# A change to a kernel

A Trainium2 kernel in raw Bass. Each change is traced through the code before it is run; then its result is given, and at the end why.

## The inputs

From the reference program:

~~~python
D_MODEL = 1024
BATCH = 1
SEQ = 256
DEPTH = 2
CHUNK = 64
D_MIX = D_MODEL
D_POOL = D_MIX // 2
POOL_WINDOWS = (2, 4, 8, 16)
N_POOL_GROUPS = len(POOL_WINDOWS)
POOL_GROUP = D_POOL // N_POOL_GROUPS
D_MLSTM = D_MIX - D_POOL
N_MLSTM_HEADS = 4
MLSTM_HEAD_DIM = D_MLSTM // N_MLSTM_HEADS
CONV_WIDTH = 4
D_IN = D_POOL + 4 * D_MLSTM + 2 * N_MLSTM_HEADS
D_FF_DENSE = ((8 * D_MODEL // 3 + 127) // 128) * 128
N_EXPERTS = 8
TOP_K = 2
D_FF_EXPERT = 7 * D_MODEL // 2
N_DENSE_LAYERS = (DEPTH + 1) // 2
N_MOE_LAYERS = DEPTH // 2
ALPHA = (2 * DEPTH) ** 0.25
BETA = (8 * DEPTH) ** -0.25
LN_EPS = 1e-5
kernel_name = "hybrid_pool_mlstm_moe_deepnorm"
_drawn_inputs = setup_inputs
def setup_inputs(seed: int = 0) -> dict:
    key = jax.random.key(seed)
    ks = jax.random.split(key, 24)
    f32 = jnp.float32
    H = N_MLSTM_HEADS
    nrm = lambda k, shape, scale: jax.random.normal(k, shape, f32) * scale
    x = nrm(ks[0], (BATCH, SEQ, D_MODEL), 1.0)
    w_in = nrm(ks[1], (DEPTH, D_MODEL, D_IN), D_MODEL ** -0.5)
    gate_bias0 = jnp.concatenate([jnp.zeros((H,), f32), jnp.linspace(3.0, 6.0, H, dtype=f32)])
    b_gates = gate_bias0[None, :] + nrm(ks[2], (DEPTH, 2 * H), 0.1)
    conv_w = nrm(ks[3], (DEPTH, CONV_WIDTH, 2 * D_MLSTM), CONV_WIDTH ** -0.5)
    conv_b = nrm(ks[4], (DEPTH, 2 * D_MLSTM), 0.02)
    pool_w = nrm(ks[5], (DEPTH, N_POOL_GROUPS, POOL_GROUP, POOL_GROUP), POOL_GROUP ** -0.5)
    pool_scale = 1.0 + nrm(ks[6], (DEPTH, D_POOL), 0.1)
    mlstm_g = 1.0 + nrm(ks[7], (DEPTH, D_MLSTM), 0.1)
    w_out = nrm(ks[8], (DEPTH, D_MIX, D_MODEL), BETA * D_MIX ** -0.5)
    ln1_g = 1.0 + nrm(ks[9], (DEPTH, D_MODEL), 0.05)
    ln1_b = nrm(ks[10], (DEPTH, D_MODEL), 0.02)
    ln2_g = 1.0 + nrm(ks[11], (DEPTH, D_MODEL), 0.05)
    ln2_b = nrm(ks[12], (DEPTH, D_MODEL), 0.02)
    wg_dense = nrm(ks[13], (N_DENSE_LAYERS, D_MODEL, D_FF_DENSE), D_MODEL ** -0.5)
    wu_dense = nrm(ks[14], (N_DENSE_LAYERS, D_MODEL, D_FF_DENSE), D_MODEL ** -0.5)
    wd_dense = nrm(ks[15], (N_DENSE_LAYERS, D_FF_DENSE, D_MODEL), BETA * D_FF_DENSE ** -0.5)
    w_router = nrm(ks[16], (N_MOE_LAYERS, D_MODEL, N_EXPERTS), D_MODEL ** -0.5)
    b_router = nrm(ks[17], (N_MOE_LAYERS, N_EXPERTS), 0.01)
    wg_exp = nrm(ks[18], (N_MOE_LAYERS, N_EXPERTS, D_MODEL, D_FF_EXPERT), D_MODEL ** -0.5)
    wu_exp = nrm(ks[19], (N_MOE_LAYERS, N_EXPERTS, D_MODEL, D_FF_EXPERT), D_MODEL ** -0.5)
    wd_exp = nrm(ks[20], (N_MOE_LAYERS, N_EXPERTS, D_FF_EXPERT, D_MODEL), BETA * D_FF_EXPERT ** -0.5)
    return {"x": x, "w_in": w_in, "b_gates": b_gates, "conv_w": conv_w, "conv_b": conv_b,
            "pool_w": pool_w, "pool_scale": pool_scale, "mlstm_g": mlstm_g, "w_out": w_out,
            "ln1_g": ln1_g, "ln1_b": ln1_b, "ln2_g": ln2_g, "ln2_b": ln2_b,
            "wg_dense": wg_dense, "wu_dense": wu_dense, "wd_dense": wd_dense,
            "w_router": w_router, "b_router": b_router,
            "wg_exp": wg_exp, "wu_exp": wu_exp, "wd_exp": wd_exp}
def setup_inputs(seed=0):
    import zlib
    import numpy as np
    out = dict(_drawn_inputs(seed))
    spreads = {}
    factors = {'conv_b': 8.0, 'b_router': 18.616}
    for name, (base, spread) in spreads.items():
        noise = np.random.default_rng([zlib.crc32(name.encode()), seed]).standard_normal(out[name].shape)
        drawn = base * np.exp(spread * noise) if base else spread * noise
        out[name] = __import__('jax').numpy.asarray(drawn.astype(out[name].dtype))
    for name, factor in factors.items():
        out[name] = (out[name] * factor).astype(out[name].dtype)
    return out
~~~

## The kernel

This version passes the check below. Parts that the changes do not touch are left out, as marked.

~~~python
from contextlib import ExitStack
import numpy as np
import concourse.bass as bass
from concourse import mybir
F32 = mybir.dt.float32
F32R = mybir.dt.float32r
I32 = mybir.dt.int32
ALU = mybir.AluOpType
ACT = mybir.ActivationFunctionType
AX_X = mybir.AxisListType.X
P = 128
T = 256
TT = T // P
D = 1024
DK = D // P
HALF = 512
LAYERS = 2
HEADS = 4
DH = 128
GROUPS = 4
# ... lines 21 to 27 left out
E = 8
# ... lines 29 to 36 left out
ALPHA = (2 * LAYERS) ** 0.25
# ... lines 38 to 116 left out
    slot, use, before, times = {}, {}, {}, [0] * (RING + 4)
# ... lines 118 to 127 left out
C_ID, C_TRI, C_ONES = 0, 128, 256
# ... lines 129 to 139 left out
class Steps:
    def __init__(self, eng, sem, base=0):
        self.eng, self.sem, self.base, self.n = eng, sem, base, 0
    def add(self, ins):
        ins.then_inc(self.sem, 1)
        self.n += 1
    def wait(self):
        self.eng.wait_ge(self.sem, self.base + self.n)
    def then(self, ins):
        self.add(ins)
        self.wait()
def build(nc, x, w_in, b_gates, conv_w, conv_b, pool_w, pool_scale, mlstm_g, w_out, ln1_g, ln1_b, ln2_g, ln2_b,
          wg_dense, wu_dense, wd_dense, w_router, b_router, wg_exp, wu_exp, wd_exp, consts, out):
    with ExitStack() as ctx:
        def sb(name, shape, dt=F32):
            return ctx.enter_context(nc.sbuf_tensor(name, shape, dt))
        def sem(name):
# ... lines 157 to 160 left out
        tokens = sb("tokens", [P, TT, D])
        work = sb("work", [P, TT, D])
        x_hi = sb("x_hi", [P, DK, T], F32R)
        x_lo = sb("x_lo", [P, DK, T], F32R)
        XG, EH = DK * P, EBLK
# ... lines 166 to 170 left out
        cst = sb("cst", [P, C_END])
        par = sb("par", [P, 160])
        GATE_W, GATE_RAW, POOL_W = LAYERS * DK * (32 + HEADS), LAYERS * DK * 2 * HEADS, GROUPS * DH
# ... lines 174 to 179 stand in the diff
        rout_b = sb("rout_b", [P, E])
        small = sb("small", [P, 2])
        stats = sb("stats", [P, TT, 2, 6])
        mv = sb("mv", [P, TT, 2])
        rstd = sb("rstd", [P, TT, 2])
# ... lines 185 to 201 left out
        xf = carve([TT, DK, P], 0)
        zqk = carve([8, PAD + T], 0)
        decay = shaped(arena[:, 0:HEADS * (T + P)], [HEADS, T + P])
        ubuf = carve([GROUPS, 16 + T])
# ... lines 206 to 212 stand in the diff
        conv_acc = shaped(arena[:, at[0] - 2 * (16 + T):at[0] - 2 * 16], [2, T])
        v_sb = carve([TT, HEADS, DH + 1])
        sigT = carve([HEADS, T])
# ... lines 216 to 219 left out
        ln_rows = {1: ln_old, 2: ln_mid, 3: ln_new}
# ... lines 221 to 259 left out
        def on_side(shape):
            n = int(np.prod(shape))
            v = side[:, at_side[0]:at_side[0] + n]
            at_side[0] += n
            return shaped(v, shape)
        gt, eq = (on_side([TT, E, E]) for n in range(2))
        logit = on_side([TT, E])
# ... lines 267 to 271 left out
        vals = on_side([5, E])
        posm, comb = vals[:, 0:TT, :], vals[:, TT:2 * TT, :]
        count = on_side([E])
        key = on_side([E])
        above = on_side([E, E])
        same = on_side([E, E])
        place = on_side([E])
        sel = on_side([E, E])
        order_f = on_side([E])
        prod = on_side([E, 5, E])
        held = on_side([E])
        flag = on_side([E])
        frank = on_side([E])
        osel = on_side([MAX_OVER, E])
# ... lines 286 to 291 stand in the diff
        bank = [psum[:, n, :] for n in range(8)]
        ident = cst[:, C_ID:C_ID + P]
        tri = cst[:, C_TRI:C_TRI + P]
        ones = cst[:, C_ONES:C_ONES + P]
# ... lines 296 to 298 left out
        landed = [sem(f"landed{n}") for n in range(RAW)]
        fetched = [sem(f"fetched{n}") for n in range(RING + 4)]
        x_in = [sem(f"x_in{t}") for t in range(TT)]
        ident_in, consts_in, par_in, gatew_in, gateb_in, poolw_in, router_in, ln_in, out_done = map(sem, (
            "ident_in", "consts_in", "par_in", "gatew_in", "gateb_in", "poolw_in", "router_in", "ln_in", "out_done"))
        hi_ready, lo_ready, hi_first, lo_first = map(sem, ("hi_ready", "lo_ready", "hi_first", "lo_first"))
        unit_done, chunk_done, par_turned, turned, dturn, gates_mm, cols_mm, bcast_mm, score_mm, pooly_mm, pv_mm, ht_mm, \
            logit_mm, pos_mm, first_mm, gather_a, gather_b, eturn_a, eturn_b, scat_mm, st_mm, tail_mm = map(sem, (
# ... lines 307 to 309 left out
        xf_act, xhi_ready, gate_i, gate_e, gate_l, zqk_ready, qk_ready, u_ready, sig_ready, decay_ready, \
            guard_ready, hstd_ready, yhi_ready, std_ready, dsilu, dhi_ready, esilu, ehi_a, ehn_ready, xg_ready, xgn_first, \
            expo_ready, ysa_ready, ysb_ready, xthi_ready, scat_ready = map(sem, (
                "xf_act", "xhi_ready", "gate_i", "gate_e", "gate_l", "zqk_ready", "qk_ready", "u_ready",
                "sig_ready", "decay_ready", "guard_ready", "hstd_ready", "yhi_ready", "std_ready", "dsilu",
                "dhi_ready", "esilu", "ehi_a", "ehn_ready", "xg_ready", "xgn_first", "expo_ready", "ysa_ready",
                "ysb_ready", "xthi_ready", "scat_ready"))
        par_ready, xf_dve, xlo_ready, absf_ready, rows_ready, conv_ready, v_ready, cols_ready, arg_ready, w_ready, \
            ypool_ready, vones_ready, hvar_ready, h_ready, ym_ready, ylo_ready, var_ready, xhat_ready, dh_ready, \
            dlo_ready, logit_ready, chosen_ready, eh_ready, elo_a, xgn_ready, xgfirst_ready, xtlo_ready, \
            acc_done, out_ready, steps, count_ready, pick_a, pick_b, pickc_ready, cur_ready, work_ready, order_ready, table_ready = map(sem, (
                "par_ready", "xf_dve", "xlo_ready", "absf_ready", "rows_ready", "conv_ready", "v_ready",
                "cols_ready", "arg_ready", "w_ready", "ypool_ready", "vones_ready", "hvar_ready", "h_ready",
                "ym_ready", "ylo_ready", "var_ready", "xhat_ready", "dh_ready", "dlo_ready", "logit_ready",
                "chosen_ready", "eh_ready", "elo_a", "xgn_ready", "xgfirst_ready", "xtlo_ready", "acc_done",
                "out_ready", "steps", "count_ready", "pick_a", "pick_b", "pickc_ready", "cur_ready", "work_ready",
                "order_ready", "table_ready"))
# ... lines 327 to 333 stand in the diff
        out_d = out.rearrange("b (t p) d -> p (b t) d", p=P)
        def par_col(name, layer, k):
            if name in R_LN:
                c = R_LN[name] + DK * layer + k
            elif name == "conv_b":
                c = R_CONVB + 8 * layer + k
            elif name == "pool_scale":
                c = R_POOLS + 4 * layer + k
            elif name == "mlstm_g":
                c = R_MG + 4 * layer + k
            else:
                c = R_CONVW + (layer * TAPS + name[1]) * 8 + k
            return par[:, c:c + 1]
        SUM_BANKS = [(0, 1), (4, 5)]
        TURN_BANKS = [(2, 3), (6, 7)]
        NORM = {1: (1, 0), 2: (2, 0), 3: (1, 1), 4: (2, 1)}
# ... lines 350 to 406 left out
        def sum_event(s, t, n):
            l = (s - 1) // 2
            if (t, n) == (TT - 1, 1):
# ... lines 410 to 415 stand in the diff
            + [esg, eh_raw[:, 0, :], eh_raw[:, 1, :], sums]
        assert len(ring) == RING + 4
# ... lines 418 to 462 left out
        def _(sp):
            def load(n, src):
                k, c = src.shape[1], src.shape[2]
                if n >= RAW:
                    sp.wait_ge(lo_ready, n - RAW + 1)
                dst = raw[:, n % RAW, :].rearrange("p (k n) -> p k n", n=c)[:, 0:k, :]
                sp.dma_start(dst, src).then_inc(landed[n % RAW], 16)
            for n, (kind, half) in enumerate(MIXER_KINDS):
                if n < TT:
                    sp.dma_start(tokens[:, n, :], x_d[:, n, :]).then_inc(x_in[n], 16)
# ... lines 473 to 478 left out
                if n == SPLIT - 1:
                    sp.dma_start(cst[:, C_TRI:], consts[:, C_TRI:]).then_inc(consts_in, 16)
# ... lines 481 to 487 left out
                    sp.dma_start(par_rows2, conv_w.rearrange("l j (k p) -> (l j k) p", p=P)).then_inc(par_in, 16)
# ... lines 489 to 492 left out
            def fetch(s, kind, src, landed_at):
# ... lines 494 to 496 left out
                sp.dma_start(dst, src).then_inc(landed_at[0], 16)
# ... lines 498 to 500 left out
            for n in LOADS:
                p, b, stream, kind, q = UNITS[n]
                if (p, stream) not in experts:
                    if p == 0:
                        sp.wait_ge(order_ready, 1)
                    at_e = 2 * p + 2 + "AB".index(stream)
                    experts[p, stream] = order_at(slice(at_e, at_e + 1))
                if n not in FIRST_SLOT:
                    if BEFORE[n] in ORDINAL:
                        sp.wait_ge(lo_ready, split_count(ORDINAL[BEFORE[n]]))
                    else:
                        sp.wait_ge(unit_done, done(BEFORE[n]))
                elif n < RAW:
                    sp.wait_ge(lo_ready, MOE_UNIT0 + n - RAW + 1)
                elif SLOT[n] in (RAW, SUM_SLOT):
                    sp.wait_ge(ylo_ready, 4 * LAYERS)
                elif SLOT[n] in EH_SLOTS:
                    sp.wait_ge(unit_done, MOE_UNIT0)
# ... lines 519 to 527 stand in the diff
            n_over = sp.value_load(order_int[0:1, MAX_ITEMS + 2:MAX_ITEMS + 3], min_val=0, max_val=MAX_OVER)
            with sp.If(0 < n_over):
                with sp.Fori(0, MAX_OVER) as j:
                    with sp.If(j < n_over):
                        e = order_at(bass.ds(j + (E + 2), 1))
                        for u, (kind, b, q) in enumerate(EXTRA):
                            if u < RING:
                                sp.wait_ge(unit_done, done_extra(j, -1))
                            else:
                                sp.wait_ge(lo_ready, split_extra(j, u - RING))
                            fetch(u % RING, kind, expert_source(kind, b, q, e), landing_extra(j, u))
            last_use, last_extra = max(n for n in range(N_UNITS) if SLOT[n] == 0) - N_UNITS, (ITEM_UNITS - 1) // RING * RING - ITEM_UNITS
            sp.wait_ge(unit_done, n_over * ITEM_UNITS + (done(N_UNITS) + max(last_use, last_extra)))
            for n, w in enumerate((ln2_g, ln2_b)):
                sp.dma_start(ln_last[:, n, :], w[LAYERS - 1:LAYERS, :].partition_broadcast(P)
                             .rearrange("p a d -> p (a d)")).then_inc(ln_last_in, 16)
            for q in range(4):
                t, n = divmod(q, 2)
                c = slice(n * HALF, (n + 1) * HALF)
                sp.wait_ge(out_ready, q + 1)
                sp.dma_start(out_d[:, t, c], tokens[:, t, c]).then_inc(out_done, 16)
            sp.wait_ge(out_done, 16 * 4)
        @block.gpsimd
        def _(pool):
# ... lines 552 to 561 left out
            g.tensor_copy(gate_w[:, :, :, 0:HEADS].rearrange("p l k h -> p (l k) h"),
                          gate_raw[:, :, :, 0:HEADS].rearrange("p l k h -> p (l k) h")).then_inc(gatew_ready, 1)
            g.tensor_copy(gate_w[:, :, :, 32:32 + HEADS].rearrange("p l k h -> p (l k) h"),
                          gate_raw[:, :, :, HEADS:].rearrange("p l k h -> p (l k) h")).then_inc(gatew_ready, 1)
            def load_ln(s):
                norm, l = NORM[s]
                for n, w in enumerate(((ln1_g, ln1_b), (ln2_g, ln2_b))[norm - 1]):
                    pool.dma_start(ln_rows[s][:, n, :], w[l:l + 1, :].partition_broadcast(P)
                                   .rearrange("p a d -> p (a d)")).then_inc(ln_in, 16)
            pool.wait_ge(landed[AHEAD], 16)
            pool.dma_start(pool_ws, pool_w[0].rearrange("g c d -> c g d")).then_inc(poolw_in, 16)
            pool.dma_start(rout_w[:], w_router[0].rearrange("(k p) e -> p k e", p=P)).then_inc(router_in, 16)
            pool.dma_start(rout_b[:], b_router[0:1, :].partition_broadcast(P)
                           .rearrange("p a e -> p (a e)")).then_inc(router_in, 16)
# ... lines 576 to 581 stand in the diff
                    pool.wait_ge(u_ready, GROUPS * l + gr + 1)
                    st.then(g.memset(ubuf[:, gr, 0:16], 0.0))
                    u = ubuf[:, gr, :]
                    src = u
                    if gr:
                        st.wait()
# ... lines 588 to 592 left out
                    st.add(g.tensor_tensor(src[:, 16:32], src[:, 16:32], cst[:, C_INV + 16 * gr:C_INV + 16 * gr + 16],
                                           ALU.mult))
                    st.then(g.tensor_scalar(src[:, 32:], src[:, 32:], 1.0 / (2 << gr), None, ALU.mult))
                    g.tensor_tensor(u[:, 16:], src[:, 16:], u[:, 16:], ALU.subtract).then_inc(pool_ready, 1)
                    pool.wait_ge(pool_ready, GROUPS * l + gr + 1)
            def convs(l):
                pool.wait_ge(absf_ready, l + 1)
                for n, c in enumerate(POOL_CONVS):
                    pool.wait_ge(zqk_ready, 8 * l + c + 1)
                    if l == 0 and n == 0:
                        pool.wait_ge(par_ready, 2)
# ... lines 604 to 621 left out
            for l in range(LAYERS):
                convs(l)
                pooling(l, range(0, 1))
                masks(l)
                pooling(l, range(1, GROUPS))
# ... lines 627 to 632 stand in the diff
                    pool.wait_ge(pooly_mm, 2)
                    pool.dma_start(pool_ws, pool_w[1].rearrange("g c d -> c g d")).then_inc(poolw_in, 16)
        @block.scalar
        def _(act):
# ... lines 637 to 639 left out
            def round_unit(s, o, kind, landed_at, free):
# ... lines 641 to 643 left out
                a.copy(high(o)[:, 0:w], ring[s][:, 0:w]).then_inc(hi_ready, 1)
# ... lines 645 to 648 left out
            def round_hi(n):
# ... lines 650 to 655 left out
                if n == 0:
                    a.copy(w_hi[:, 0, 0:UNIT // 2], raw[:, 0, 0:UNIT // 2]).then_inc(hi_first, 1)
                    a.copy(w_hi[:, 0, UNIT // 2:], raw[:, 0, UNIT // 2:]).then_inc(hi_ready, 1)
                else:
                    a.copy(w_hi[:, n % HIGH, :], raw[:, n % RAW, :]).then_inc(hi_ready, 1)
            def ahead():
                round_hi(at_unit[0])
                at_unit[0] += 1
            def norm_std(s, t):
                act.wait_ge(var_ready, TT * (s - 1) + t + 1)
                a.activation(rstd[:, t, 0:1], mv[:, t, 1:2], ACT.Sqrt, bias=eps_col).then_inc(std_ready, 1)
            def tile(s, t):
                act.wait_ge(turned, 2 * (TT * s + t) + 1)
                if s == 1 and t == 0:
                    act.wait_ge(par_ready, 2)
                for k in range(DK // 2):
                    src = bank[TURN_BANKS[t][0]][:, k * P:(k + 1) * P]
                    if s == 0:
                        a.copy(xf[:, t, k, :], src).then_inc(xf_act, 1)
                    else:
                        norm, l = NORM[s]
                        a.activation(xf[:, t, k, :], src, ACT.Identity, bias=par_col((norm, "b"), l, k),
                                     scale=par_col((norm, "g"), l, k)).then_inc(xf_act, 1)
# ... lines 679 to 685 left out
            def mixer(l):
# ... lines 687 to 696 left out
                def copies(kind, c0):
                    for c in range(4):
                        act.wait_ge(*chunk_event(l, kind, c))
                        a.copy(zqk[:, c0 + c, PAD:], bank[c][:, 0:T]).then_inc(zqk_ready, 1)
                def silu(c):
                    if c in POOL_CONVS:
                        n = POOL_CONVS.index(c)
                        act.wait_ge(convp_ready, 2 * l + n + 1)
                        acc = acc_pool[:, n, :]
                    else:
                        n = DVE_CONVS.index(c)
                        act.wait_ge(conv_ready, len(DVE_CONVS) * l + n + 1)
                        acc = conv_acc[:, n % 2, :]
                    a.activation(qkT[:, c, :], acc, ACT.Silu, bias=par_col("conv_b", l, c)) \
                        .then_inc(qk_ready, 1)
                ahead()
                copies("q", 0)
                if l == 0:
                    act.wait_ge(consts_in, 16)
                    a.copy(head_sel, cst[0:HEADS, C_SEL:C_SEL + HEADS * P]).then_inc(sel_ready, 1)
                if l:
                    act.wait_ge(tokens_ready, TT * 2)
                silu(0)
                silu(1)
                ahead()
                ahead()
                copies("k", 4)
                silu(4)
                silu(5)
# ... lines 726 to 739 stand in the diff
                act.wait_ge(cols_ready, l + 1)
                a.activation(guard[:].rearrange("p t h -> p (t h)"), cols[:, 1].rearrange("p t h -> p (t h)"),
                             ACT.Exp, scale=-1.0).then_inc(guard_ready, 1)
                pool_input(GROUPS - 1)
                ahead()
                ahead()
                ahead()
                def y_round(at_y):
                    a.copy(y_hi[at_y], yT[at_y]).then_inc(yhi_ready, 1)
# ... lines 749 to 763 left out
            def dense():
                def silu(b, t):
                    act.wait_ge(*dense_event("g", b, t))
                    if b:
                        act.wait_ge(dturn, TT * b)
                    w = dense_chunks(b) * P
                    a.activation(dsg[:, t, 0:w], bank[GATE_BANKS[t]][:, 0:w], ACT.Silu).then_inc(dsilu, 1)
                def hidden_hi(b, t):
# ... lines 772 to 775 left out
                    a.copy(dh_hi[:, b % 2, 0:n, t * P:(t + 1) * P],
                           dense_turn_bank(b, t)[:, 0:n * P].rearrange("p (j c) -> p j c", c=P)).then_inc(dhi_ready, 1)
                for unit in DENSE_ORDER[:-2]:
                    kind, b, half = unit
                    ahead()
# ... lines 781 to 784 left out
                    if kind == "g" and half == dense_halves(b) - 1:
                        for t in range(TT):
                            silu(b, t)
            def norm(s):
# ... lines 789 to 798 stand in the diff
                a.copy(xt_hi[:, t, :], tokens[:, t, :]).then_inc(xthi_ready, 1)
            for t in range(TT):
                tile(0, t)
                ahead()
# ... lines 803 to 812 stand in the diff
                a.activation(expo[:, t, :], logit[:, t, :], ACT.Exp, bias=top[:, t:t + 1]).then_inc(expo_ready, 1)
            ahead()
            def four(x, n):
                return x[:, 4 * n:4 * n + 4, :].rearrange("p k c -> p (k c)")
            def take_both(p, q):
                act.wait_ge(gather_a, gathered(p, q)[0])
                ks = slice(2 * q, 2 * q + 2)
                hi, lo = (bank[n][:, 0:2 * BOTH].rearrange("p (k c) -> p k c", c=BOTH) for n in GATHER_BANKS)
                a.copy(xg_hi[:, ks, :], hi[:, :, 0:P])
                a.copy(xg_lo[:, ks, :], lo[:, :, 0:P])
                a.copy(xg_n[:, ks, :], hi[:, :, P:]).then_inc(xg_ready, 1)
            def take_extra(j, n):
                act.wait_ge(gather_a, gathered_extra(j, n)[0])
                a.copy(four(xg_lo, n), bank[GATHER_BANKS[1]])
                a.copy(four(xg_hi, n), bank[GATHER_BANKS[0]]).then_inc(xg_ready, 1)
            def take_b():
                act.wait_ge(gather_b, 1)
                a.copy(xg_n.rearrange("p k c -> p (k c)"), bank[FIRST_B_BANK]).then_inc(xgn_first, 1)
# ... lines 831 to 841 left out
            def start_sums(t):
                act.wait_ge(xtlo_ready, t + 1)
                a.mul(tokens[:, t, :], tokens[:, t, :], ALPHA).then_inc(work_ready, 1)
# ... lines 845 to 848 left out
            def experts():
                for n, (p, b, stream, kind, q) in enumerate(UNITS):
# ... lines 851 to 872 left out
                    if b == 0 and step == ("A", "d", DOWN_UNITS - 1):
                        act.wait_ge(unit_done, done(n))
                        a.copy(y_a, wide_bank(SUM_A, D)).then_inc(ysa_first, 1)
                    if b == 0 and step == ("B", "d", DOWN_UNITS - 1):
                        act.wait_ge(unit_done, done(n))
                        a.copy(y_b, bank[SUM_B]).then_inc(ysb_first, 1)
                    if b == 0 and step == STEP_SLOTS:
# ... lines 880 to 882 left out
                        a.copy(scat.rearrange("p a t -> p (a t)"), bank[GATHER_BANKS[0]]).then_inc(scat_ready, 1)
                    if b == EXP_BLOCKS - 1 and step in GATHER and not last:
                        take_both(p + 1, GATHER[step])
            def extra(j):
# ... lines 887 to 893 left out
                for u, (kind, b, q) in enumerate(EXTRA):
# ... lines 895 to 908 left out
                    if kind == "d" and b == 0 and q == DOWN_UNITS - 1:
                        act.wait_ge(unit_done, done_extra(j, u))
                        a.copy(y_x, wide_bank(SUM_A, D)).then_inc(ysx_first, 1)
                act.wait_ge(st_mm, i + 1)
                a.copy(scat_x, bank[GATHER_BANKS[0]][:, 0:T]).then_inc(scat_ready, 1)
            for n in range(2):
                act.wait_ge(first_mm, n + 1)
                a.copy(four(xg_hi, n), bank[FIRST_BANKS[n][0]]).then_inc(xg_ready, 1)
            act.wait_ge(first_mm, 3)
            a.copy(four(xg_lo, 0), bank[FIRST_BANKS[0][1]]).then_inc(xglo_first, 1)
# ... lines 919 to 926 left out
            for t in range(TT):
                act.wait_ge(mean_ready, t + 1)
                a.activation(rstd[:, t, 0:1], mv[:, t, 1:2], ACT.Sqrt, bias=eps_col).then_inc(std_ready, 1)
        @block.vector
        def _(dve):
# ... lines 932 to 944 left out
            def subtract_lo(n):
# ... lines 946 to 948 left out
                if n == 0:
                    dve.wait_ge(hi_first, 1)
                    v.tensor_tensor(w_lo[:, 0, 0:UNIT // 2], raw[:, 0, 0:UNIT // 2],
                                    w_hi[:, 0, 0:UNIT // 2].bitcast(F32), ALU.subtract).then_inc(lo_first, 1)
                    dve.wait_ge(hi_ready, 1)
                    v.tensor_tensor(w_lo[:, 0, UNIT // 2:], raw[:, 0, UNIT // 2:],
                                    w_hi[:, 0, UNIT // 2:].bitcast(F32), ALU.subtract).then_inc(lo_ready, 1)
# ... lines 956 to 959 left out
                v.tensor_tensor(w_lo[:, n % SPLIT, :], raw[:, n % RAW, :], w_hi[:, n % HIGH, :].bitcast(F32),
                                ALU.subtract).then_inc(lo_ready, 1)
            def ahead():
                subtract_lo(at_unit[0])
                at_unit[0] += 1
            def tile(s, t):
                dve.wait_ge(turned, 2 * (TT * s + t) + 2)
                if s == 1 and t == 0:
                    dve.wait_ge(par_ready, 2)
                for k in range(DK // 2, DK):
                    src = bank[TURN_BANKS[t][1]][:, (k - 4) * P:(k - 3) * P]
                    if s == 0:
                        v.tensor_copy(xf[:, t, k, :], src).then_inc(xf_dve, 1)
                    else:
                        norm, l = NORM[s]
                        v.tensor_scalar(xf[:, t, k, :], src, par_col((norm, "g"), l, k),
                                        par_col((norm, "b"), l, k), ALU.mult, ALU.add).then_inc(xf_dve, 1)
            def x_low(s, t):
                for n in range(2):
                    dve.wait_ge(xhi_ready, 2 * TT * s + 2 * t + n + 1)
                    at_x = (slice(None), slice(4 * n, 4 * n + 4), slice(t * P, (t + 1) * P))
                    v.tensor_tensor(x_lo[at_x], xf[:, t, 4 * n:4 * n + 4, :], x_hi[at_x].bitcast(F32),
                                    ALU.subtract).then_inc(xlo_ready, 1)
            def mixer(l):
# ... lines 984 to 1014 left out
                if l == 0:
                    for n, (r, c) in enumerate(((96, 0), (64, 96))):
                        dve.wait_ge(par_turned, n + 1)
                        v.tensor_copy(par[:, c:c + r], bank[(4, 5)[n]][:, 0:r]).then_inc(par_ready, 1)
                    dve.wait_ge(par_ready, 2)
                ahead()
                def conv(c):
                    n = DVE_CONVS.index(c)
                    dve.wait_ge(zqk_ready, 8 * l + c + 1)
                    if n >= 2:
                        dve.wait_ge(qk_ready, 8 * l + SILU_ORDER.index(DVE_CONVS[n - 2]) + 1)
# ... lines 1026 to 1076 left out
                st.wait()
                for rd_, gd, den in dens:
                    st.add(v.scalar_tensor_tensor(out=rd_, in0=den, scalar=-1.0, in1=rd_, op0=ALU.mult, op1=ALU.max))
                st.wait()
# ... lines 1081 to 1095 left out
                def head_stats(t):
# ... lines 1097 to 1101 left out
                    st.wait()
                    for h in range(HEADS):
                        st.add(v.bn_stats(hstats[:, t, h, :], h_norm[t][:, h * DH:(h + 1) * DH]))
                    st.wait()
# ... lines 1106 to 1128 left out
                for t in range(TT):
                    dve.wait_ge(ht_mm, TT * l + t + 1)
                    for h in range(HEADS):
                        v.scalar_tensor_tensor(out=yT[:, GROUPS + h, t * P:(t + 1) * P],
# ... lines 1133 to 1135 left out
                                               op0=ALU.mult, op1=ALU.mult).then_inc(ym_ready, 1)
# ... lines 1137 to 1139 left out
            def residual_half(s, t, n):
                c = slice(n * HALF, (n + 1) * HALF)
                dve.wait_ge(*sum_event(s, t, n))
# ... lines 1143 to 1145 left out
            def normalise(s, t):
                st.wait()
                v.bn_aggr(mv[:, t, :], stats[:, t].rearrange("p a b -> p (a b)")).then_inc(var_ready, 1)
                dve.wait_ge(std_ready, TT * (s - 1) + t + 1)
                dve.wait_ge(var_ready, TT * (s - 1) + t + 1)
                st.then(v.reciprocal(rstd[:, t, 1:2], rstd[:, t, 0:1]))
                v.tensor_scalar(work[:, t, :], work[:, t, :], mv[:, t, 0:1], rstd[:, t, 1:2],
                                ALU.subtract, ALU.mult).then_inc(xhat_ready, 1)
            def dense():
# ... lines 1155 to 1160 left out
                def hidden_lo(b, t):
# ... lines 1162 to 1164 left out
                    v.tensor_tensor(dh_lo[at_h], dense_turn_bank(b, t)[:, 0:n * P].rearrange("p (j c) -> p j c", c=P),
                                    dh_hi[at_h].bitcast(F32), ALU.subtract).then_inc(dlo_ready, 1)
                for unit in DENSE_ORDER[:-2]:
                    kind, b, half = unit
                    ahead()
                    if unit in (("u", 1, 0), ("u", 1, 1)):
                        token_rows(1, half)
# ... lines 1172 to 1178 left out
            def norm(s):
                if s > 1:
                    dve.wait_ge(tokens_ready, TT * (s - 1))
                for t in range(TT):
# ... lines 1183 to 1195 stand in the diff
                st.then(v.tensor_tensor(tokens[:, t, :], work[:, t, :], ln_rows[s][:, 0, :], ALU.mult))
                v.tensor_tensor(tokens[:, t, :], tokens[:, t, :], ln_rows[s][:, 1, :], ALU.add) \
                    .then_inc(tokens_ready, 1)
            def token_low(t):
                dve.wait_ge(xthi_ready, t + 1)
                v.tensor_tensor(xt_lo[:, t, :], tokens[:, t, :], xt_hi[:, t, :].bitcast(F32),
                                ALU.subtract).then_inc(xtlo_ready, 1)
            for t in range(TT):
                tile(0, t)
                x_low(0, t)
# ... lines 1206 to 1219 stand in the diff
                le = logit[:, t, :].unsqueeze(2).to_broadcast([P, E, E])
                st.add(v.tensor_tensor(gt[:, t], lj, le, ALU.is_gt))
                st.add(v.tensor_tensor(eq[:, t], lj, le, ALU.is_equal))
            st.wait()
            lt = cst[:, C_LT:C_LT + E * E].rearrange("p (e j) -> p e j", e=E)
            for t in range(TT):
                st.add(v.tensor_tensor(eq[:, t], eq[:, t], lt, ALU.mult))
            st.wait()
            st.then(v.tensor_tensor(gt.rearrange("p t e j -> p (t e j)"), gt.rearrange("p t e j -> p (t e j)"),
                                    eq.rearrange("p t e j -> p (t e j)"), ALU.add))
            st.then(v.tensor_reduce(rank.rearrange("p t e -> p (t e)"), gt.rearrange("p t e j -> p (t e) j"),
# ... lines 1231 to 1241 stand in the diff
                                           op0=ALU.add, op1=ALU.mult))
            st.then(v.tensor_scalar(posm, posm, -1.0, None, ALU.add))
            def wide_picks(slot_of):
                for t in range(TT):
                    v.tensor_scalar(pick[:, t, :], iota, slot_of(t), None, ALU.is_equal).then_inc(pick_a, 1)
            def wide_slots(to, slot_of, combine_of):
                for t in range(TT):
                    v.tensor_scalar(to[:, t, :], iota, slot_of(t), combine_of(t), ALU.is_equal, ALU.mult) \
# ... lines 1250 to 1254 left out
            def narrow_slots(slot_of, combine_of):
                twice = iota[:, 0:NARROW].unsqueeze(1).to_broadcast([P, 2, NARROW])
                for t in range(TT):
# ... lines 1258 to 1264 stand in the diff
                dve.wait_ge(pos_mm, 2)
                v.tensor_copy(count, bank[1][:, 0:E]).then_inc(count_ready, 1)
# ... lines 1267 to 1270 left out
                st.then(v.tensor_tensor(same, same, lt, ALU.mult))
# ... lines 1272 to 1275 left out
                st.then(v.tensor_tensor(above, sel, each(cst[:, C_CE:C_CE + E], E), ALU.mult))
# ... lines 1277 to 1279 left out
            def combine_weights():
# ... lines 1281 to 1286 left out
                st.wait()
            def item_tables(u):
# ... lines 1289 to 1314 left out
                elif u == TABLE_STEPS[7]:
                    for j in range(MAX_OVER):
                        st.add(v.tensor_tensor(oprod[:, j], oval, each(osel[:, j, :], 5), ALU.mult))
                    st.wait()
# ... lines 1319 to 1344 left out
            def hidden(pieces):
# ... lines 1346 to 1348 left out
                v.tensor_tensor(last[0], last[0], last[1], ALU.mult).then_inc(eh_ready, 1)
            def hidden_low(ready):
                for n in range(4):
                    js = slice(4 * n, min(4 * n + 4, ECHUNKS))
                    dve.wait_ge(ehi_a, ready + n + 1)
                    v.tensor_tensor(eh_lo[:, js, :].rearrange("p j c -> p (j c)"),
                                    bank[WORK_A + n][:, 0:(js.stop - js.start) * P],
                                    eh_hi[:, js, :].rearrange("p j c -> p (j c)").bitcast(F32),
                                    ALU.subtract).then_inc(elo_a, 1)
# ... lines 1358 to 1434 left out
            def mean(t):
                st.wait()
                v.bn_aggr(mv[:, t, :], stats[:, t].rearrange("p a b -> p (a b)")).then_inc(mean_ready, 1)
            def scale(t):
                dve.wait_ge(std_ready, TT * 3 + t + 1)
                st.then(v.reciprocal(rstd[:, t, 1:2], rstd[:, t, 0:1]))
            def result(t, n):
# ... lines 1442 to 1444 left out
                v.scalar_tensor_tensor(out=tokens[:, t, c], in0=work[:, t, c], scalar=rstd[:, t, 1:2],
                                       in1=ln_last[:, 1, c], op0=ALU.mult, op1=ALU.add).then_inc(out_ready, 1)
# ... lines 1447 to 1457 left out
        def _(pe):
            mm = nc.tensor.matmul
# ... lines 1460 to 1462 left out
            def product(psum, left, right, first, last):
                mm(psum, left[0], right[0], start=first, stop=False)
# ... lines 1465 to 1483 stand in the diff
                        last.then_inc(turned, 1)
            def tile_arrived(s, t, half):
                pe.wait_ge(xhi_ready, 2 * TT * s + 2 * t + half + 1)
                pe.wait_ge(xlo_ready, 2 * TT * s + 2 * t + half + 1)
            def x_parts(k, c=slice(None)):
                return x_hi[:, k, c], x_lo[:, k, c]
            def mixer(l):
# ... lines 1491 to 1505 left out
                def gates():
                    if l == 0:
                        pe.wait_ge(gatew_ready, 2)
# ... lines 1509 to 1547 left out
                if l == 0:
                    pe.wait_ge(par_ready, 2)
                pe.wait_ge(sel_ready, 1)
# ... lines 1551 to 1565 left out
                pe.wait_ge(qk_ready, 8 * (l + 1))
# ... lines 1567 to 1593 left out
                def project(q, t):
                    w = parts_of(mixer_unit(l, "w", q), D)
                    for half in range(2):
                        for kk in range(2):
                            y = (slice(None), 2 * q + kk, slice(t * P, (t + 1) * P))
                            r = (slice(None), kk, slice(half * HALF, (half + 1) * HALF))
                            last = product(bank[SUM_BANKS[t][half]][:, :], (y_hi[y], y_lo[y]),
                                           (w[0][r], w[1][r]), q == 0 and kk == 0, q == 3 and kk == 1)
                        if (t, half) == (TT - 1, 1):
                            last.then_inc(unit_done, 1)
                        elif q == 3:
                            last.then_inc(chunk_done, 1)
                        if (t, q, half) == (1, 2, 0):
# ... lines 1607 to 1612 stand in the diff
                pool_maps(1)
                pe.wait_ge(ypool_ready, 2 * l + 1)
                pe.wait_ge(hvar_ready, TT * (l + 1))
# ... lines 1616 to 1701 left out
            for _ in range(7):
                mm(bank[5][:, 0:P], ident, ident, start=True, stop=True)
            turn(0, 1)
            mixer(0)
            dense()
            mixer(1)
# ... lines 1708 to 1725 stand in the diff
                    for t in range(TT):
                        last = mm(psum[:, at_c:at_c + width], parts_[:, t, k * P:(k + 1) * P], picks[:, t, :],
                                  start=t == 0, stop=t == TT - 1)
# ... lines 1729 to 1812 left out
            def start_phase(p, b, stream, kind):
                i = EXP_BLOCKS * p + b
                if (stream, kind) == ("A", "g"):
                    if i == 0:
                        pe.wait_ge(xg_ready, 2)
                        pe.wait_ge(xglo_first, 1)
# ... lines 1819 to 1983 left out
~~~

## The check

Each version is built for the chip and then run in the instruction-level simulator with its race detector on. The run must end, and the outputs must be finite and agree with the reference within bounds. A version can fail by a data race, a semaphore race, a deadlock, NaN or inf, wrong values, a read of memory that it has not written, or a refusal by the build. The simulator fills memory that was never written with NaN and refuses most reads of bytes that still belong to an earlier tile.

## Change 1, to the kernel above

~~~diff
--- before.py
+++ after.py
@@ -174,6 +174,7 @@
         side = sb("side", [P, GATE_W + GATE_RAW + POOL_W])
         gate_w = side[:, 0:GATE_W].rearrange("p (l k h) -> p l k h", l=LAYERS, k=DK)
         gate_raw = side[:, GATE_W:GATE_W + GATE_RAW].rearrange("p (l k h) -> p l k h", l=LAYERS, k=DK)
+        rout_gb = side[:, GATE_W:GATE_W + GATE_RAW].rearrange("p (k c) -> p k c", k=DK)
         pool_ws = side[:, GATE_W + GATE_RAW:].rearrange("p (g d) -> p g d", g=GROUPS)
         gate_b = sb("gate_b", [P, LAYERS])
         rout_w = sb("rout_w", [P, DK, E])
@@ -206,7 +207,7 @@
         h_norm = [arena[:, at[0] - GROUPS * (16 + T):][:, 0:D_MLSTM],
                   arena[:, HEADS * (T + P):HEADS * (T + P) + D_MLSTM]]
         POOL_CONVS = (2, 3)
-        SILU_ORDER = (0, 1, 4, 5, 2, 6, 7, 3)
+        SILU_ORDER = (0, 1, 4, 5, 2, 6, 3, 7)
         DVE_CONVS = tuple(c for c in range(8) if c not in POOL_CONVS)
         acc_pool, prod_pool = ubuf[:, 0:2, 16:], ubuf[:, 2, 16:]
         ptmp = carve([2, 16 + T])
@@ -286,6 +287,7 @@
         oval = on_side([5, E])
         oprod = on_side([MAX_OVER, 5, E])
         n_over_f = on_side([1])
+        rout_sum, rout_c = (on_side([E]) for n in range(2))
         assert at_side[0] <= GATE_W + GATE_RAW + POOL_W
         order_int = sb("order_int", [P, MAX_ITEMS + 3], I32)
         psum = ctx.enter_context(nc.psum_tensor("bank", [P, 8, HALF], F32))
@@ -327,7 +329,8 @@
         small_ready, gatew_zero, gatew_ready, pool_steps, convp_ready, pool_ready, mask_ready, \
             tokens_ready = map(sem, ("small_ready", "gatew_zero", "gatew_ready", "pool_steps", "convp_ready",
                                     "pool_ready", "mask_ready", "tokens_ready"))
-        sel_ready, xglo_first = map(sem, ("sel_ready", "xglo_first"))
+        sel_ready, xglo_first, res_ready, routgb_ready, routsum_mm = map(sem, (
+            "sel_ready", "xglo_first", "res_ready", "routgb_ready", "routsum_mm"))
         ln_last_in, mean_ready, ysa_first, ysb_first, ysx_first, ysx_ready = map(sem, (
             "ln_last_in", "mean_ready", "ysa_first", "ysb_first", "ysx_first", "ysx_ready"))
         x_d = x.rearrange("b (t p) d -> p (b t) d", p=P)
@@ -410,6 +413,8 @@
                 return unit_done, DENSE_UNIT0 + DENSE_UNITS if s == 2 else mixer_unit(l, "w", 3) + 1
             return chunk_done, (CHUNKS_MIXER + CHUNKS_DENSE if s == 2 else CHUNKS0[l] + CHUNKS_MIXER) - 3 + 2 * t + n + 1
         def xf_event(s, t, n):
+            if s == 3:
+                return xf_act, 4 * TT * 3 + 2 * t + n + 1
             return (xf_act, xf_dve)[n], 4 * (TT * s + t + 1)
         ring = [raw[:, (MOE_UNIT0 + n) % RAW, :] for n in range(RAW)] \
             + [arena[:, ARENA - UNIT:], arena[:, 0:UNIT], work[:].rearrange("p t d -> p (t d)")] \
@@ -519,9 +524,9 @@
                 elif SLOT[n] == ESG_SLOT:
                     sp.wait_ge(tokens_ready, TT * 3)
                 elif SLOT[n] == RAW + 1:
-                    sp.wait_ge(logit_mm, 1)
+                    sp.wait_ge(logit_mm, TT)
                 else:
-                    sp.wait_ge(logit_mm, 1)
+                    sp.wait_ge(logit_mm, TT)
                     sp.wait_ge(tokens_ready, TT * 3)
                 fetch(SLOT[n], kind, expert_source(kind, b, q, experts[p, stream]), landing(n))
             sp.wait_ge(table_ready, 1)
@@ -576,6 +581,7 @@
             st = Steps(pool, pool_steps)
             def pooling(l, groups):
                 if 0 in groups:
+                    pool.wait_ge(qk_ready, 8 * (l + 1))
                     pool.wait_ge(u_ready, GROUPS * l + 1)
                     st.then(g.memset(ptmp[:, :, 0:16], 0.0))
                 for gr in groups:
@@ -627,6 +633,13 @@
                 pool.wait_ge(ym_ready, TT * HEADS * (l + 1))
                 load_ln(2 * l + 1)
                 if l + 1 < LAYERS:
+                    pool.wait_ge(router_in, 32)
+                    pool.wait_ge(par_ready, 2)
+                    pool.wait_ge(gatew_ready, 2)
+                    for k in range(DK):
+                        for n, gb in enumerate("gb"):
+                            g.tensor_scalar(rout_gb[:, k, n * E:(n + 1) * E], rout_w[:, k, :], par_col((NORM[3][0], gb), 1, k),
+                                            None, ALU.mult).then_inc(routgb_ready, 1)
                     pool.wait_ge(ylo_ready, 4)
                     pool.wait_ge(ln_in, 32)
                     load_ln(2)
@@ -726,14 +739,14 @@
                 ahead()
                 silu(2)
                 silu(6)
-                silu(7)
                 silu(3)
                 def pool_input(c):
                     act.wait_ge(*chunk_event(l, "p", c))
                     a.copy(ubuf[:, c, 16:], bank[c][:, 0:T]).then_inc(u_ready, 1)
-                act.wait_ge(qk_ready, 8 * (l + 1))
+                act.wait_ge(qk_ready, 8 * l + 7)
                 for c in range(GROUPS - 1):
                     pool_input(c)
+                silu(7)
                 for h in range(HEADS):
                     act.wait_ge(arg_ready, HEADS * l + h + 1)
                     a.activation(decay[:, h, :], decay[:, h, :], ACT.Exp).then_inc(decay_ready, 1)
@@ -789,10 +802,21 @@
                 norm_std(s, 0)
                 ahead()
                 tile(s, 0)
-                if s == 3:
-                    token_high(0)
                 norm_std(s, 1)
                 tile(s, 1)
+                ahead()
+            def router_tile(t):
+                for n in range(2):
+                    act.wait_ge(turned, 2 * (TT * 3 + t) + n + 1)
+                    a.copy(xf[:, t, 4 * n:4 * n + 4, :].rearrange("p k c -> p (k c)"), bank[TURN_BANKS[t][n]]) \
+                        .then_inc(xf_act, 1)
+            def router_norm():
+                router_tile(0)
+                norm_std(3, 0)
+                ahead()
+                token_high(0)
+                router_tile(1)
+                norm_std(3, 1)
                 ahead()
             def token_high(t):
                 act.wait_ge(tokens_ready, TT * 2 + t + 1)
@@ -803,10 +827,11 @@
             ahead()
             for l in range(LAYERS):
                 mixer(l)
-                norm(2 * l + 1)
                 if l == 0:
+                    norm(1)
                     dense()
                     norm(2)
+            router_norm()
             token_high(1)
             act.wait_ge(logit_ready, 1)
             for t in range(TT):
@@ -1183,13 +1208,9 @@
                     for n in range(2):
                         residual_half(s, t, n)
                     normalise(s, t)
-                    if s < 3 or t == 0:
-                        ahead()
+                    ahead()
                     tile(s, t)
-                    if s < 3:
-                        x_low(s, t)
-                    else:
-                        token_rows(s, t)
+                    x_low(s, t)
             def token_rows(s, t):
                 dve.wait_ge(ln_in, 32 * s)
                 dve.wait_ge(xhat_ready, TT * (s - 1) + t + 1)
@@ -1206,14 +1227,56 @@
                 ahead()
             for l in range(LAYERS):
                 mixer(l)
-                norm(2 * l + 1)
                 if l == 0:
+                    norm(1)
                     dense()
                     norm(2)
-            dve.wait_ge(logit_mm, 1)
-            dve.wait_ge(router_in, 32)
+            def router_residual(t, n):
+                c = slice(n * HALF, (n + 1) * HALF)
+                dve.wait_ge(*sum_event(3, t, n))
+                v.scalar_tensor_tensor(out=work[:, t, c], in0=tokens[:, t, c], scalar=ALPHA, in1=bank[SUM_BANKS[t][n]][:, :],
+                                       op0=ALU.mult, op1=ALU.add).then_inc(res_ready, 1)
+            def router_stats(t):
+                dve.wait_ge(res_ready, 2 * t + 2)
+                for n in range(2):
+                    st.add(v.bn_stats(stats[:, t, n, :], work[:, t, n * HALF:(n + 1) * HALF]))
+                st.wait()
+                v.bn_aggr(mv[:, t, :], stats[:, t].rearrange("p a b -> p (a b)")).then_inc(var_ready, 1)
+                dve.wait_ge(std_ready, TT * 2 + t + 1)
+                dve.wait_ge(var_ready, TT * 2 + t + 1)
+                st.then(v.reciprocal(rstd[:, t, 1:2], rstd[:, t, 0:1]))
+            def row_scaled(t):
+                dve.wait_ge(ln_in, 32 * 3)
+                st.add(v.scalar_tensor_tensor(out=tokens[:, t, :], in0=work[:, t, :], scalar=mv[:, t, 0:1],
+                                              in1=ln_rows[3][:, 0, :], op0=ALU.subtract, op1=ALU.mult))
+            def row_shifted(t):
+                st.wait()
+                v.scalar_tensor_tensor(out=tokens[:, t, :], in0=tokens[:, t, :], scalar=rstd[:, t, 1:2],
+                                       in1=ln_rows[3][:, 1, :], op0=ALU.mult, op1=ALU.add).then_inc(tokens_ready, 1)
+            def logit_of(t):
+                dve.wait_ge(logit_mm, TT)
+                st.wait()
+                st.then(v.scalar_tensor_tensor(out=logit[:, t, :], in0=rout_sum, scalar=mv[:, t, 0:1],
+                                               in1=bank[0][:, t * E:(t + 1) * E], op0=ALU.mult, op1=ALU.add))
+                st.add(v.scalar_tensor_tensor(out=logit[:, t, :], in0=logit[:, t, :], scalar=rstd[:, t, 1:2],
+                                              in1=rout_c, op0=ALU.mult, op1=ALU.add))
+            dve.wait_ge(tokens_ready, TT * 2)
+            for n in range(2):
+                router_residual(0, n)
+            router_stats(0)
+            ahead()
+            row_scaled(0)
+            row_shifted(0)
+            router_residual(1, 0)
+            token_low(0)
+            router_residual(1, 1)
+            dve.wait_ge(routsum_mm, 1)
+            st.add(v.tensor_scalar(rout_sum, bank[2][:, 0:E], -1.0, None, ALU.mult))
+            st.add(v.tensor_tensor(rout_c, bank[2][:, E:2 * E], rout_b[:], ALU.add))
+            router_stats(1)
+            row_scaled(1)
             for t in range(TT):
-                st.add(v.tensor_tensor(logit[:, t, :], bank[0][:, t * E:(t + 1) * E], rout_b[:], ALU.add))
+                logit_of(t)
             st.wait()
             for t in range(TT):
                 lj = logit[:, t, :].unsqueeze(1).to_broadcast([P, E, E])
@@ -1231,11 +1294,11 @@
                                     AX_X, ALU.add))
             v.tensor_scalar(chosen.rearrange("p t e -> p (t e)"), rank.rearrange("p t e -> p (t e)"),
                             TOP_K - 0.5, None, ALU.is_lt).then_inc(chosen_ready, 1)
+            row_shifted(1)
             dve.wait_ge(chosen_ready, 1)
             st.then(v.tensor_reduce(top, logit, AX_X, ALU.max))
             v.tensor_scalar(top, top, -1.0, None, ALU.mult).then_inc(logit_ready, 1)
             st.add(v.tensor_copy(vals[:, 2 * TT, :], cst[:, C_CE:C_CE + E]))
-            token_low(1)
             dve.wait_ge(pos_mm, 1)
             st.then(v.scalar_tensor_tensor(out=posm.rearrange("p t e -> p (t e)"), in0=bank[0][:, 2 * E:4 * E],
                                            scalar=1.0, in1=chosen.rearrange("p t e -> p (t e)"),
@@ -1258,7 +1321,7 @@
                     v.tensor_scalar(pickc_n[:, t, :].rearrange("p (a c) -> p a c", a=2), twice, slot_of(t),
                                     combine_of(t), ALU.is_equal, ALU.mult).then_inc(pickc_ready, 1)
             wide_picks(lambda t: posm[:, t, 0:1])
-            token_low(0)
+            token_low(1)
             def each(x, n):
                 return x.unsqueeze(1).to_broadcast([P, n, E])
             def item_order():
@@ -1465,19 +1528,25 @@
                 mm(psum, left[0], right[1], start=False, stop=False)
                 return mm(psum, left[1], right[0], start=False, stop=last)
             def logits(t, ks):
-                pe.wait_ge(router_in, 32)
                 for k in ks:
                     pe.wait_ge(*xf_event(3, t, k // 4))
-                    last = mm(bank[0][:, t * E:(t + 1) * E], xf[:, t, k, :], rout_w[:, k, :],
+                    last = mm(bank[0][:, t * E:(t + 1) * E], xf[:, t, k, :], rout_gb[:, k, 0:E],
                               start=k == 0, stop=k == DK - 1)
-                return last
+                last.then_inc(logit_mm, 1)
+            def router_sums():
+                pe.wait_ge(routgb_ready, 2 * DK)
+                for k in range(DK):
+                    last = mm(bank[2][:, 0:2 * E], ones, rout_gb[:, k, :], start=k == 0, stop=k == DK - 1)
+                last.then_inc(routsum_mm, 1)
             def turn(s, t):
                 if s == 0:
                     pe.wait_ge(x_in[t], 16)
-                else:
+                elif s < 3:
                     pe.wait_ge(xhat_ready, TT * (s - 1) + t + 1)
                 src = tokens if s == 0 else work
                 for k in range(DK):
+                    if s == 3 and k % 4 == 0:
+                        pe.wait_ge(res_ready, 2 * t + k // 4 + 1)
                     last = tr(bank[TURN_BANKS[t][k // 4]][:, (k % 4) * P:(k % 4 + 1) * P],
                               src[:, t, k * P:(k + 1) * P], ident)
                     if k % 4 == 3:
@@ -1607,6 +1676,7 @@
                             turn(2 * l + 1, 0)
                         elif l and (t, q, half) == (1, 3, 0):
                             logits(0, range(DK))
+                            router_sums()
                 pe.wait_ge(ylo_ready, 4 * l + 1)
                 arrived(mixer_unit(l, "w", 0))
                 project(0, 0)
@@ -1708,18 +1778,18 @@
             def unread(n, psum):
                 for _ in range(n):
                     mm(psum, parts[:, 0:P], parts[:, 0:HALF], start=True, stop=True)
-            unread(9, bank[1])
+            unread(3, bank[1])
             turn(3, 1)
-            unread(6, bank[1])
-            logits(1, range(DK)).then_inc(logit_mm, 1)
-            unread(10, bank[1])
+            unread(3, bank[1])
+            logits(1, range(DK))
+            unread(12, bank[1])
             pe.wait_ge(chosen_ready, 1)
             mm(bank[0][:, 2 * E:3 * E], tri, chosen[:, 0, :], start=True, stop=True)
             mm(bank[0][:, 3 * E:4 * E], ones, chosen[:, 0, :], start=True, stop=False)
             mm(bank[0][:, 3 * E:4 * E], tri, chosen[:, 1, :], start=False, stop=True).then_inc(pos_mm, 1)
             mm(bank[1][:, 0:E], ones, chosen[:, 0, :], start=True, stop=False)
             mm(bank[1][:, 0:E], ones, chosen[:, 1, :], start=False, stop=True).then_inc(pos_mm, 1)
-            unread(8, bank[2])
+            unread(5, bank[2])
             def gather_half(parts_, picks, n, psum, width, c0):
                 for k in range(4 * n, 4 * n + 4):
                     at_c = (k % 4) * P + c0
~~~

### Trace

1. Hunks in order.
- `rout_gb` [P,8,16]: a new view of the `gate_raw` bytes, `side[576:704]`.
- `SILU_ORDER`: 3 now precedes 7.
- `rout_sum`, `rout_c`: two more `on_side([E])`.
- New semaphores `res_ready`, `routgb_ready`, `routsum_mm`.
- `xf_event(3,t,n)` becomes `xf_act` at 24+2t+n+1.
- SP waits `logit_mm` at 2.
- Pool `pooling` waits `qk_ready` 8(l+1).
- Pool writes `rout_gb` in layer 0.
- Act: `silu(7)` moves behind three `pool_input`, the wait drops to 8l+7.
- Act: `norm` loses `token_high(0)`; `router_tile`, `router_norm` replace `norm(3)`.
- DVE: `norm` is simplified; the router block replaces `norm(3)`.
- DVE: `row_shifted(1)` added, `token_low` calls swapped.
- PE: `logits` reads `rout_gb` and increments per tile; `router_sums` writes `bank[2][:, 0:16]`; `turn(3,t)` waits `res_ready`.
- PE: `router_sums()` follows `logits(0, ...)`; `unread` counts change.

2. Side offsets. GATE_W = 2·8·36 = 576, GATE_RAW = 128, POOL_W = 512, total 1216. `on_side` hands out `gt` (2·8·8 = 128), `eq` (128), `logit` (16), then lines 267 to 271, which are left out and hold at least some of `rank`, `chosen`, `top`, `expo` (16, 16, 2, 16 by use, about 50). The start value of `at_side` is left out. From a start of 0: `logit` ends at 272, the small ones near 322, `vals` 40 to 362, `count`, `key` to 378, `above`, `same` to 506, `place` to 514, `sel` 514 to 578, `order_f` to 586, `prod` (320) to 906. So `sel`, `order_f` and `prod` share bytes with `rout_gb` (576 to 704). They are written in `item_order` and `item_tables`, after DVE waits on `logit_mm` 2 and `routsum_mm` 1, which follow every PE read of `rout_gb`. No clash.

3. Where do `rout_sum` and `rout_c` land? After `prod`: `held`, `flag`, `frank` to 930, then `osel` 8M, `oval` 40, `oprod` 40M, `n_over_f` 1: 971+48M. MAX_OVER is left out. With 512 assignments and slots of 128, M up to 4 gives 1163, plus 16 is 1179, under 1216; M = 5 would give 1227 and trip the assert. These bytes lie in `pool_ws`, read by PE in `pool_maps` of layer 1, earlier in PE order than `router_sums`. DVE writes after `routsum_mm`. The Trainium skill, TensorE: Matmul & The Clock Gate, states that matmuls start and end in program order, so that write is ordered.

4. `rout_gb` production. Pool waits `router_in` 32 (`rout_w`, `rout_b`), `par_ready` 2, `gatew_ready` 2 (its own reads of `gate_raw`), then 16 increments; PE waits `routgb_ready` 16 only in `router_sums`. But `logits(0, range(DK))` runs before `router_sums()`, reads `rout_gb[:, k, 0:E]`, and has lost `pe.wait_ge(router_in, 32)`. Is the read ordered after the Pool writes?

5. Chains from those writes. After the 16 `tensor_scalar` the Pool queue waits `ylo_ready` 4, `ln_in` 32, `pooly_mm` 2, issues DMAs, then runs layer 1: `convs(1)`, `pooling`, `masks`. Each increment there sits on a later Pool instruction. The Trainium skill, GPSIMD Engine Reference, says each Q7 core serves its own 16 partitions instruction after instruction, and an instruction completes only when all eight cores finish it. A later Pool compute instruction over 128 partitions therefore completes after each core has left the `rout_gb` writes. `convp_ready` of layer 1 feeds `silu(2)`, `qk_ready` 16, and `pe.wait_ge(qk_ready, 8 * (l + 1))` in PE `mixer(1)`, ahead of `logits(0)`. The per-core order through a whole layer closes the read; nobody waits on `routgb_ready` itself before it, which leaves this the thinnest link.

6. `silu(7)` after the pool inputs. `pool_input(c)` writes `ubuf[:, c, 16:]` for c = 0..2, aliasing `acc_pool`, `prod_pool`. `act.wait_ge(qk_ready, 8l+7)` covers silus 0,1,4,5,2,6,3; `silu(3)` waited for the last Pool conv. `silu(7)` reads `conv_acc[:, 1]` (n = 5), carved in `ptmp`'s bytes; Pool's memset of `ptmp` now waits `qk_ready` 8(l+1). DVE `conv(7)` waits for silu of `DVE_CONVS[3]` = 5, index 3, value 8l+4, met early. `silu(7)` needs only DVE, so no cycle. The `decay` Exp waits `arg_ready` as before.

7. Counts. `xf_act`: s = 0,1,2 give 4·2·3 = 24; `router_tile(0)` gives 25, 26 and `router_tile(1)` 27, 28, matching `xf_event`. `turned` waits 13, 14, 15, 16 match `turn(3,·)`. `var_ready`, `std_ready`: 5 and 6 on both sides. `tokens_ready`: 5 from `row_shifted(0)`, 6 from `row_shifted(1)`; `token_high` waits 5 and 6. `ahead()`: Act twice, DVE once, equal to the old `norm(3)`. `xtlo_ready` now counts tile 0 then tile 1, agreeing with `start_sums`.

8. Bank 2. `turn(3,0)` writes banks 2, 3; Act reads them (`xf_act` 25, 26); `logits(0)` waits for both; `router_sums` then writes bank 2 with `start` at k = 0. DVE reads it after `routsum_mm`. `unread(5, bank[2])` comes after `chosen_ready`, which follows an `st.wait()` covering both reads. PE work between `router_sums` and then touches banks 5, 1, 6, 7, 0.

9. Banks 0 and 1. `logits(0)` overwrites bank 0, read by `router_residual(0,0)`; `turn(3,0)` waited `res_ready` 1 and 2. `unread(3, bank[1])` likewise follows `res_ready` 2. `logits(1)` restarts bank 0's written bits but keeps tile 0's data; DVE reads after `logit_mm` 2.

10. Deadlock? PE at (1,2,0): `turn(3,0)` needs `res_ready` 2, from tile 0's `chunk_done`. PE at (1,3,0): `logits(0)` needs Act `router_tile(0)`, first in `router_norm`. DVE `router_residual(1,0)` needs `chunk_done` at (1,3,0), posted before the logits; `token_low(0)` needs `token_high(0)`, after `tokens_ready` 5; `router_residual(1,1)` needs the final `unit_done`. Act `router_tile(1)` needs `turn(3,1)`, `res_ready` 4. Every wait has an independent producer.

11. DVE neighbours. `row_scaled(0)` overwrites `tokens[:,0]` after `res_ready` 2, and uses `mv` after `var_ready`. `row_shifted` opens with `st.wait()`. `logit_of` opens with `st.wait()`, covering `rout_sum`, `rout_c`. `row_scaled(1)` follows `res_ready` 4. `router_residual` writes `work` after `tokens_ready` 4. SP's refill of `work` waits `logit_mm` 2 and `tokens_ready` 6, after the turns and `row_scaled(1)`; the `xf` slot waits `logit_mm` 2. Each new DVE op has at most one PSUM input.

12. Values. With r the residual, logit = rstd·(r·(gW) − mean·Σ gW) + Σ bW + b_router. `rout_sum` = −Σ gW, `rout_c` = Σ bW + `rout_b`; "gb" gives g at columns 0:8, b at 8:16; `NORM[3]` = (1,1). Tokens: (r − mean)·g·rstd + b. Both agree with the layer norm, in fp32 matmuls as before.

13. Weighing. No certain fault is found. The possible ones, in order: the `logits(0)` read of `rout_gb` ahead of the `routgb_ready` wait (a race), then the side-space assert. The first, the riskiest new access, is closed by `pe.wait_ge(qk_ready, 8 * (l + 1))` through Pool's layer 1 convs. The version is expected to pass.

Verdict before the run: it passes the check (chance of passing: 72 in 100).

### Result

The version passed the check. It also gave the right result on a Trainium2 chip.

## Why change 1 passed

A near version failed with a data race:

~~~text
PsumBankConflict: PSUM bank conflict (core 0): PE WRITE(bank) and the earlier DVE READ(bank) both use PSUM bank 0, partitions 0-31, and nothing orders them: the earlier instruction is DVE instruction #388 and engine PE is only synchronized with DVE instructions through #386.
Prior Instruction I-4775 : DVE TensorTensor out=[dt.float32@side_set+1173:[[1216, 128], [1, 8]]] in=[dt.float32@bank_set+40:[[4096, 128], [1, 8]], dt.float32@rout_b_set:[[8, 128], [1, 8]]] op=AluOpType.add  update:S[steps]++1
[cut]
~~~

From that version to this one:

~~~diff
--- before.py
+++ after.py
@@ -1255,5 +1255,5 @@
                                        in1=ln_rows[3][:, 1, :], op0=ALU.mult, op1=ALU.add).then_inc(tokens_ready, 1)
             def logit_of(t):
-                dve.wait_ge(logit_mm, t + 1)
+                dve.wait_ge(logit_mm, TT)
                 st.wait()
                 st.then(v.scalar_tensor_tensor(out=logit[:, t, :], in0=rout_sum, scalar=mv[:, t, 0:1],
@@ -1272,6 +1272,6 @@
             router_residual(1, 1)
             dve.wait_ge(routsum_mm, 1)
-            st.add(v.tensor_scalar(rout_sum, bank[0][:, 4 * E:5 * E], -1.0, None, ALU.mult))
-            st.add(v.tensor_tensor(rout_c, bank[0][:, 5 * E:6 * E], rout_b[:], ALU.add))
+            st.add(v.tensor_scalar(rout_sum, bank[2][:, 0:E], -1.0, None, ALU.mult))
+            st.add(v.tensor_tensor(rout_c, bank[2][:, E:2 * E], rout_b[:], ALU.add))
             router_stats(1)
             row_scaled(1)
@@ -1537,5 +1537,5 @@
                 pe.wait_ge(routgb_ready, 2 * DK)
                 for k in range(DK):
-                    last = mm(bank[0][:, 4 * E:6 * E], ones, rout_gb[:, k, :], start=k == 0, stop=k == DK - 1)
+                    last = mm(bank[2][:, 0:2 * E], ones, rout_gb[:, k, :], start=k == 0, stop=k == DK - 1)
                 last.then_inc(routsum_mm, 1)
             def turn(s, t):
@@ -1676,6 +1676,6 @@
                             turn(2 * l + 1, 0)
                         elif l and (t, q, half) == (1, 3, 0):
+                            logits(0, range(DK))
                             router_sums()
-                            logits(0, range(DK))
                 pe.wait_ge(ylo_ready, 4 * l + 1)
                 arrived(mixer_unit(l, "w", 0))
~~~

The weak place is the PSUM bank that holds the router column sums, because PE keeps writing bank 0 while DVE reads them. The Trainium skill, PSUM — Partial Sum Buffer, states that two engines on one bank and quadrant collide even on disjoint columns, and the message applies the same rule.

The near version put the sums in `bank[0][:, 4 * E:6 * E]`. I-4775 reads `bank_set+40`, which is `5 * E`: the `rout_c` add, DVE #388. PE was synchronized only through #386, likely `router_residual(1, 1)`, the `res_ready` 4 wait in `turn(3, 1)`. The unnamed PE write is then likely `logits(1, range(DK))` into columns 8 to 15.

Here the sums go to `bank[2][:, 0:2 * E]`. Placing `router_sums()` after `logits(0, range(DK))` puts that write behind the `xf_act` 25 and 26 waits, so after Act's read of bank 2. The next printed PE write there, `unread(5, bank[2])`, follows `pe.wait_ge(chosen_ready, 1)`, which comes after an `st.wait()` covering both DVE reads.

`dve.wait_ge(logit_mm, TT)` holds `logit_of(0)` off bank 0 until `logits(1)` ends; `t + 1` would leave that pair unordered (not run alone).

The trace in hindsight. The forecast was right. Steps 8 and 9 decided it, closing banks 2 and 0; step 13 ranked the `rout_gb` read above them.

Step 3 is false in "plus 16 is 1179": the message puts `rout_c` at `side_set+1173`, so it ends at 1181, still under 1216. The error likely comes from step 2's guessed "about 50".

Steps 2 and 3 rested on left-out sizes and a guessed MAX_OVER, step 5 on left-out `convs` lines, step 11 on left-out slot constants. The build settles the side assert. The simulator accepted the `logits(0)` read of `rout_gb` before the `routgb_ready` wait, which stands in the passing version; a chip run gave the right result.

To carry over. When a change adds a small matmul output into spare columns of a PSUM bank, list the later PE writes to that whole bank and find the wait that puts each behind the DVE or Act read. Disjoint columns do not separate them.
